# A change to a kernel

A Trainium2 kernel in Tile. Each change is traced through the code before it is run; then its result is given, and at the end why.

## The inputs

From the reference program:

~~~python
D_MODEL = 2048
BATCH = 1
SEQ = 512
DEPTH = 2
MIX_WIDTH = D_MODEL
EPS = 1e-6
BLOCK = 128
NEG = -1e30
SWA_WIDTH = MIX_WIDTH // 2
SWA_HEAD_DIM = 64
SWA_Q_HEADS = SWA_WIDTH // SWA_HEAD_DIM
SWA_KV_HEADS = 2
SWA_GROUP = SWA_Q_HEADS // SWA_KV_HEADS
WINDOW = 128
MLA_WIDTH = MIX_WIDTH - SWA_WIDTH
MLA_V_DIM = 128
MLA_HEADS = MLA_WIDTH // MLA_V_DIM
MLA_NOPE_DIM = 128
MLA_ROPE_DIM = 64
MLA_QK_DIM = MLA_NOPE_DIM + MLA_ROPE_DIM
Q_LORA_RANK = 384
KV_LORA_RANK = 256
ROPE_THETA = 10000.0
A_Q = SWA_Q_HEADS * SWA_HEAD_DIM
A_KV = SWA_KV_HEADS * SWA_HEAD_DIM
A_GATE = SWA_WIDTH
B_GATE = MLA_WIDTH
IN_WIDTH = A_Q + 2 * A_KV + A_GATE + Q_LORA_RANK + KV_LORA_RANK + MLA_ROPE_DIM + B_GATE
DEPTH_2 = 1
N_META = 16
SB_HEADS = 8
SB_HEAD_DIM = D_MODEL // 16
SB_WIDTH = SB_HEADS * SB_HEAD_DIM
POOL_WINDOWS = (2, 4, 8, 16)
POOL_GROUPS = len(POOL_WINDOWS)
POOL_WIDTH = D_MODEL // 2
POOL_GROUP_DIM = POOL_WIDTH // POOL_GROUPS
Q_BLOCK = 128
RMS_EPS = 1e-6
def setup_inputs(seed=0):
    out = dict(first_inputs(seed))
    for name, value in second_inputs(seed + 1).items():
        if name != "x":
            out[name + "_2"] = value
    return out
def setup_inputs(seed=0):
    import zlib
    import numpy as np
    out = dict(_drawn_inputs(seed))
    spreads = {}
    factors = {'attn_norm_g': 6.916,
     'swa_sinks': 3.745,
     'q_a_norm_g': 8.0,
     'kv_a_norm_g': 8.0,
     'meta_tokens_2': 4.388,
     'norm_gain_2': 5.622,
     'final_gain_2': 2.845}
    for name, (base, spread) in spreads.items():
        noise = np.random.default_rng([zlib.crc32(name.encode()), seed]).standard_normal(out[name].shape)
        drawn = base * np.exp(spread * noise) if base else spread * noise
        out[name] = __import__('jax').numpy.asarray(drawn.astype(out[name].dtype))
    for name, factor in factors.items():
        out[name] = (out[name] * factor).astype(out[name].dtype)
    return out
~~~

## The kernel

This version passes the check below. Parts that the changes do not touch are left out, as marked.

~~~python
import math
from collections import deque
from contextlib import ExitStack
import numpy as np
import concourse.bass as bass
import concourse.tile as tile
from concourse import mybir
from concourse.masks import make_identity
from concourse._compat import with_exitstack
F32 = mybir.dt.float32
F32R = mybir.dt.float32r
AF = mybir.ActivationFunctionType
ALU = mybir.AluOpType
AX = mybir.AxisListType
P = 128
S = 512
NB = S // P
DM = 2048
NC = DM // P
DEPTH = 2
EPS = 1e-6
NEG = -1e30
NM = 16
W = S + NM
HW_ = W // 2
NPAIR = 8
NHEAD = 8
SB = 8
MLA_SCALE = 192.0 ** -0.5
SB_SCALE = 128.0 ** -0.5
SLOPES = [2.0 ** (-8.0 * (h + 1) / 16.0) for h in range(16)]
POOL_W = (2, 4, 8, 16)
GRP = 3
NSLOT = 76
M2 = NM // 2
GPLAIN = 6
PRE = 4
EARLYT = 4
HEADS = {("ga", 0): 0, ("ga", 2): 1, ("ga", 4): 2, ("ga", 6): 3, ("pu", 1): 4, ("pu", 3): 5, ("pu", 5): 6, ("pu", 7): 7}
HN = S // 2
NPLAIN = 4
NSPILL = 8
SUMPAIRS = 38
NSIDE = 3
TP_WAIT = 4000
def _order1():
    seq = [("cq", 0), ("cq", 1), ("cq", 2), ("ckv", 0), ("ckv", 1), ("kr", 0)]
    for p in range(4):
        seq += [("pa", p), ("gb", 2 * p), ("pb", p), ("pc", p), ("gb", 2 * p + 1)]
    seq += [("ka", 0), ("va", 0), ("qa", 0)]
    for i in range(1, NPAIR):
        seq += [("qa", i), ("ga", i - 1)]
    return seq + [("ga", NPAIR - 1)]
def _order2():
    seq = [("gp", i) for i in range(8)]
    for g in range(4):
        seq += [("u", 2 * g), ("u", 2 * g + 1), ("k", 2 * g), ("k", 2 * g + 1), ("pw", g)]
    for kind, n in (("q", SB), ("v", SB), ("ma", NC), ("mp", NC), ("ga", SB), ("pu", NC), ("au", NC)):
        seq += [(kind, i) for i in range(n)]
    return seq
def _plain(kind, i):
    return kind == "ga" or kind == "gp" and i < GPLAIN
SEQ1 = _order1()
SEQ2 = _order2()
WCOLS = 1024
V_ATTN_G = 0
V_QA_G = V_ATTN_G + DEPTH * NC
V_KV_G = V_QA_G + DEPTH * 3
V_FIN1 = V_KV_G + DEPTH * 2
V_NORM2 = V_FIN1 + NC
V_PSC = V_NORM2 + NC
V_FIN2 = V_PSC + 8
V_SINK = V_FIN2 + NC
V_N = V_SINK + DEPTH * 16
C_COS = 0
C_SIN = C_COS + S
C_DELTA = C_SIN + S
C_DIAG = C_DELTA + 256
C_MASKB = C_DIAG + S
C_NTRI = C_MASKB + S
C_NTRIM = C_NTRI + P
C_NONE = C_NTRIM + P
C_WIN = C_NONE + P
C_ROWM = C_WIN + 240
C_N = C_ROWM + 8
@with_exitstack
def trunk_kernel(ctx, tc, xT, w_in, w_qkv, w_out, w_in2, w_pool, w_aup, w_pup, w_out2, metaT, vec, cst, outT):
    nc = tc.nc
    const = ctx.enter_context(tc.tile_pool(name="const", bufs=1))
    slots = ctx.enter_context(tc.tile_pool(name="slots", bufs=NSLOT))
    wp = ctx.enter_context(tc.tile_pool(name="wp", bufs=3))
    small = ctx.enter_context(tc.tile_pool(name="small", bufs=4))
    psum = ctx.enter_context(tc.tile_pool(name="psum", bufs=1, space=bass.MemoryType.PSUM))
    nc.scalar.preload_act_table_set("natural_log_exp_and_others")
    def slot(name, dt=F32, cols=S):
        t = slots.tile([P, W], dt, tag="s", name=name)
        return t[:, :cols]
    def ps_mm(name, cols=S):
        return psum.tile([P, S], F32, tag="mm", name=name, bufs=4)[:, :cols]
    def ps_at(name, cols=S):
        return psum.tile([P, S], F32, tag="at", name=name, bufs=4)[:, :cols]
    def f32(t):
        return t.bitcast(F32)
    def tt(out, a, b, op):
        nc.vector.tensor_tensor(out, a, b, op)
    def stt(out, a, s, b, op0, op1):
        nc.vector.scalar_tensor_tensor(out, a, s, b, op0, op1)
    def act(out, x, func, bias=0.0, scale=1.0, accum_out=None):
        if accum_out is None:
            nc.scalar.activation(out, x, func, bias=bias, scale=scale)
        else:
            nc.scalar.activation(out, x, func, bias=bias, scale=scale, accum_out=accum_out)
    def halves(t):
        return t.rearrange("p (h c) -> p h c", h=2)
    def real(t):
        return halves(t)[:, :, M2:]
    def split(src, name, cols=S, hi=None, lo=None):
        if hi is None:
            hi = slot(name + "h", F32R, cols)
            lo = slot(name + "l", F32R, cols)
        nc.scalar.copy(hi, src)
        tt(lo, src, f32(hi), ALU.subtract)
        return hi, lo
    clock = [0.0]
    def mm(out, a, b, start, stop, passes=1):
        clock[0] += passes * max(b.free_size() / 2.4, 53.0) + 3.0
        last_pe[0] = nc.tensor.matmul(out, a, b, start=start, stop=stop, skip_group_check=True).ins
    def transp(out, x):
        clock[0] += 110.0
        nc.tensor.transpose(out, x, ident)
    def mm3(out, ah, al, bh, bl, start, stop):
        mm(out, ah, bh, start, False)
        mm(out, ah, bl, False, False)
        mm(out, al, bh, False, stop)
    def mm2(out, a, bh, bl, start, stop):
        mm(out, a, bh, start, False)
        mm(out, a, bl, False, stop)
    vecs = const.tile([P, V_N], F32, name="vecs")
    nc.scalar.dma_start(vecs, vec)
    ident = const.tile([P, P], F32, name="ident")
    make_identity(nc, ident)
    ones = const.tile([P, P], F32, name="ones")
    nc.vector.memset(ones, 1.0)
    ones_r = const.tile([P, P], F32R, name="ones_r")
    nc.vector.tensor_copy(ones_r, ones)
    def vcol(i):
        return vecs[:, i:i + 1]
    wq = deque()
    wready = deque()
    def w_raw(src, n, tag="wr", bufs=3):
        raw = wp.tile([P, WCOLS], F32, tag=tag, name=tag, bufs=bufs)[:, :n]
        nc.sync.dma_start(raw, src)
        return raw
    def load_w_dma():
        src, n = wq.popleft()
        return w_raw(src, n), n
    wsd = tc.dram_tile([SUMPAIRS, 2, P, WCOLS + 16], F32, name="wsd")[:, :, :, :WCOLS]
    presum = deque()
    last_pe = [None, 0]
    def plan_sums(pairs):
        assert len(pairs) <= SUMPAIRS
        for p in range(0, len(pairs), 2):
            ops = []
            for k in range(p, min(p + 2, len(pairs))):
                a11, a12, a21, a22 = pairs[k]
                ops += [(wsd[k, 0], a21, 0), (wsd[k, 1], a21, 0)]
            for k in range(p, min(p + 2, len(pairs))):
                a11, a12, a21, a22 = pairs[k]
                ops += [(wsd[k, 0], a22, 1), (wsd[k, 1], a11, 1)]
            presum.extend(ops)
    def behind_pe(ins):
        tc.add_manual_dep(ins.ins, last_pe[0].name, mybir.DependencyInfo(
            mybir.DependencyClass.Sync, mybir.DependencyReason.DATA), reason="pace")
    def sum_step():
        dst, src, add = presum.popleft()
        kw = {"accum_op": ALU.add} if add else {}
        behind_pe(nc.gpsimd.dma_start(dst, src, **kw))
    def pair_steps(p, a11, a12, a21, a22, n):
        st = {}
        def raw(name, src, **kw):
            st[name] = w_raw(src, n, **kw)
            return st[name]
        def plus(name):
            tt(st["s"], st["s"], st[name], ALU.add)
            return st["s"]
        make = [lambda: raw("s", wsd[p, 0], tag="ws", bufs=2), lambda: raw("a11", a11), lambda: plus("a11"),
                lambda: raw("a12", a12), lambda: raw("s3", wsd[p, 1]), lambda: plus("a12"), lambda: raw("a22", a22)]
        return [(f, n) for f in make]
    def load_w_split(raw, n):
        hi = wp.tile([P, WCOLS], F32R, tag="wh", name="wh")[:, :n]
        lo = wp.tile([P, WCOLS], F32R, tag="wl", name="wl")[:, :n]
        nc.scalar.copy(hi, raw)
        tt(lo, raw, f32(hi), ALU.subtract)
        wready.append((hi, lo))
    def next_w():
        while len(wready) < 2 and wq:
            if callable(wq[0][0]):
                make, n = wq.popleft()
                load_w_split(make(), n)
            else:
                load_w_split(*load_w_dma())
            last_pe[1] += 1
            if last_pe[1] > 12 and last_pe[1] % 4 and presum:
                sum_step()
        return wready.popleft()
# ... lines 206 to 230 left out
    def start_side(g, delay=0.0):
        side.append([g, clock[0] + delay])
    def step(e):
        try:
            e[1] = clock[0] + (next(e[0]) or 0.0)
        except StopIteration:
            side.remove(e)
    def tick():
        for e in side[:NSIDE]:
            if e[1] <= clock[0]:
                step(e)
    def need(ready):
        while not ready():
            e = min(side[:NSIDE], key=lambda e: e[1])
            clock[0] = max(clock[0], e[1])
            step(e)
    def run_gemm(nu, nk, rhs, wide=False, group=1, n=S):
        g = gemm(group, nu, nk, rhs, wide, n)
        while True:
            try:
                next(g)
            except StopIteration as e:
                return e.value if wide or group > 1 else e.value[0]
            tick()
    def t_set(a, b, ra, rb):
        w = a[0].shape[1]
        n = w // 2
        lo, hi = slice(0, n), slice(n, w)
        t12, t34 = slot("t12", F32, w), slot("t34", F32, w)
        tt(t12[:, lo], ra[:, lo], ra[:, hi], ALU.subtract)
        tt(t34[:, lo], ra[:, hi], rb[:, hi], ALU.subtract)
        tt(t12[:, hi], rb[:, hi], t12[:, lo], ALU.add)
        tt(t34[:, hi], rb[:, lo], t12[:, hi], ALU.subtract)
        p12, p34 = split(t12, "t12", w), split(t34, "t34", w)
        def cut(p, sl):
            return p[0][:, sl], p[1][:, sl]
        return {"t1": cut(p12, lo), "t2": cut(p12, hi), "t3": cut(p34, lo), "t4": cut(p34, hi),
                "b11": cut(a, lo), "b21": cut(b, lo), "b22": cut(b, hi)}
    def run_pair(ts, nk, skip=0):
        n = ts[0]["t1"][0].shape[1] - skip
        z, x, y = ps_mm("z", n), ps_mm("x", n), ps_mm("y", n)
        def prod(ps, key, first, last):
            wh, wl = next_w()
            for k in range(nk):
                sl = slice(k * P, (k + 1) * P)
                bh, bl = ts[k][key]
                mm3(ps, wh[:, sl], wl[:, sl], bh[:, skip:], bl[:, skip:], first and k == 0, last and k == nk - 1)
                tick()
        prod(z, "t1", True, True)
        m = slot("m15", F32, 2 * n)
        m1, m5 = m[:, :n], m[:, n:]
        nc.scalar.copy(m5, z)
        prod(x, "b11", True, True)
        nc.scalar.copy(m1, x)
        prod(y, "t2", True, True)
        ab = slot("ab", F32, 2 * n)
        a, b = ab[:, :n], ab[:, n:]
        tt(a, m1, y, ALU.subtract)
        prod(x, "b21", False, True)
        prod(y, "t3", False, True)
        tt(b, y, m1, ALU.subtract)
        prod(z, "b22", False, True)
        prod(y, "t4", False, True)
        return x, (a, z), (y, m1), (b, m5)
    def pair_out(c, sc):
        w = sc.shape[1]
        n = w // 2
        t0, t1 = slot("c0", F32, w), slot("c1", F32, w)
        tt(t0[:, :n], c[0], sc[:, :n], ALU.mult)
        tt(t1[:, n:], c[3][0], c[3][1], ALU.subtract)
        tt(t0[:, n:], c[1][0], c[1][1], ALU.add)
        tt(t0[:, n:], t0[:, n:], sc[:, n:], ALU.mult)
        tt(t1[:, :n], c[2][0], c[2][1], ALU.subtract)
        tt(t1, t1, sc, ALU.mult)
        return t0, t1
    def rsqrt_m(out, m, n):
        t = slot("rs_t", F32, n)
        act(t, m, AF.Ln)
        act(out, t, AF.Exp, scale=-0.5)
        stt(t, out, -0.5, out, ALU.mult, ALU.mult)
        tt(t, t, m, ALU.mult)
        stt(out, t, 1.5, out, ALU.add, ALU.mult)
    def rsqrt_of(out, msum, inv_d, n):
        m = slot("rs_m", F32, n)
        nc.vector.tensor_scalar(m, msum, inv_d, EPS, op0=ALU.mult, op1=ALU.add)
        rsqrt_m(out, m, n)
    def colsum(parts, n=S):
        ah, al = parts
        ps = ps_at("csum", n)
        mm2(ps, ones_r, ah, al, True, True)
        return ps
    class SumSq:
        def __init__(self, name, cols=S):
            self.acc = None
            self.name = name
            self.cols = cols
        def add(self, x, n=None):
            q = slot(self.name + "q", F32, self.cols)
            act(q, x, AF.Square)
            if self.acc is None:
                self.acc = q
            else:
                nc.gpsimd.tensor_tensor(self.acc, self.acc, q, ALU.add)
    def gate_sigmoid(g, name):
        a = slot(name + "a")
        act(a, g, AF.Abs)
        act(a, a, AF.Exp, scale=-1.0)
        act(a, a, AF.Ln, bias=1.0)
        stt(a, g, 0.0, a, ALU.min, ALU.subtract)
        act(a, a, AF.Exp)
        return a
    def gate_silu(ps, r, name, eng=nc.gpsimd):
        g = slot(name + "g")
        tt(g, ps, r, ALU.mult)
        return silu(g, name, eng)
    def silu(g, name, eng=nc.gpsimd):
        a = gate_sigmoid(g, name)
        eng.tensor_tensor(g, g, a, ALU.mult)
        return g
    cos_t = slot("cos_t")
    sin_t = slot("sin_t")
    delta_t = slot("delta_t", F32, 256)
    diag_t = slot("diag_t")
    ident_r = const.tile([P, P], F32R, name="ident_r")
    nc.vector.tensor_copy(ident_r, ident)
    def load_consts1():
        nc.sync.dma_start(cos_t, cst[:, C_COS:C_COS + S])
        nc.sync.dma_start(sin_t, cst[:, C_SIN:C_SIN + S])
        nc.sync.dma_start(delta_t, cst[:, C_DELTA:C_DELTA + 256])
        nc.sync.dma_start(diag_t, cst[:, C_DIAG:C_DIAG + S])
    xrd = tc.dram_tile([P, NC, W], F32, name="xrd")
    xd = [tc.dram_tile([P, NC, S], F32, name=f"xd{i}") for i in range(2)]
    def split_g(x, g, name):
        hi = slot(name + "h", F32R)
        lo = slot(name + "l", F32R)
        nc.scalar.mul(hi, x, g)
        stt(lo, x, g, f32(hi), ALU.mult, ALU.subtract)
        return hi, lo
    def swa_prep(kf, vf, res):
        kz = []
        for kv in range(2):
# ... lines 372 to 374 left out
            off = slice(64 - kv * 64, 128 - kv * 64)
            split(kf[on], "", hi=h[on], lo=l[on])
            nc.scalar.copy(h[off], f32(h[on]))
            nc.scalar.copy(l[off], f32(l[on]))
# ... lines 379 to 385 left out
        for kv in range(2):
            v = slot(f"vz{kv}", F32R).rearrange("p (b c) -> p b c", c=P)
            on = slice(kv * 64, kv * 64 + 64)
            off = slice(64 - kv * 64, 128 - kv * 64)
            split(tv[:, :, on], "", hi=v[:, :, on], lo=v[:, :, off])
            vz.append(v)
        res["kz"], res["vz"] = kz, vz
    def swa_pair(i, qps, r, st, nsink, gate, ydst):
        qf = slot("qf")
        stt(qf, qps, 0.125, r, ALU.mult, ALU.mult)
        qs_t = []
        for kv in range(2):
            t = slot("qs", F32R)
            on = slice(kv * 64, kv * 64 + 64)
            off = slice(64 - kv * 64, 128 - kv * 64)
            split(qf[on], "", hi=t[on], lo=t[off])
            qs_t.append(t)
        al = slot("alibi")
        for kv in range(2):
            nc.gpsimd.tensor_scalar(al[:, kv * 256:(kv + 1) * 256], delta_t, -SLOPES[kv * 8 + i], None, op0=ALU.mult)
        yield 4500
        while "vz" not in st:
            yield 500
        kz, vz = st["kz"], st["vz"]
        nm = small.tile([P, 8], F32, tag="nm", name="nm")
        rs = small.tile([P, 8], F32, tag="rs", name="rs")
        es = small.tile([P, 8], F32, tag="es", name="es")
        pts = []
        for b in range(NB):
            sc = ps_at("sc")
            c0 = P if b == 0 else 0
            qs = slice(b * P, (b + 1) * P)
            ks = slice(max(b - 1, 0) * P, (b + 1) * P)
            pt = slot("p")
            for kv in range(2):
                kh, kl = kz[kv]
                js = slice(kv * 256 + c0, kv * 256 + 256)
                mm2(sc[:, js], qs_t[kv][:, qs], kh[:, ks], kl[:, ks], True, True)
            for kv in range(2):
                js = slice(kv * 256 + c0, kv * 256 + 256)
                j = 2 * b + kv
                nc.vector.tensor_tensor_reduce(pt[:, js], sc[:, js], al[:, js], -1.0, nsink[:, 2 * i + kv:2 * i + kv + 1],
                                               ALU.add, ALU.min, nm[:, j:j + 1])
                act(pt[:, js], pt[:, js], AF.Exp, bias=nm[:, j:j + 1], scale=-1.0, accum_out=rs[:, j:j + 1])
            pts.append(pt)
# ... lines 431 to 442 left out
        todo = []
        def pv(j, nq, th, tl, first):
            for kv in range(2):
                cs = slice(kv * nq * P, (kv + 1) * nq * P)
                mm2(o[kv][:, j * P:(j + nq) * P], vz[kv][:, j, :], th[:, cs], tl[:, cs], first, j == 3)
# ... lines 448 to 462 left out
        pv(*todo.pop())
        while ("a", i) not in gate:
            yield 500
        y = slot("ya")
        for kv in range(2):
# ... lines 468 to 470 left out
            tt(y[on], o[kv][on], y[on], ALU.add)
        nc.gpsimd.tensor_tensor(y, y, gate.pop(("a", i)), ALU.mult)
        ydst[8 + i] = y
    def lora_norm(pss, gcol, name, res):
        sq = SumSq(name + "s")
        for t in pss:
# ... lines 477 to 480 left out
        rc = slot(name + "r")
        rsqrt_of(rc, cs, 1.0 / (len(pss) * P), S)
        out = []
        for k, t in enumerate(pss):
            tt(t, t, rc, ALU.mult)
            out.append(split_g(t, vcol(gcol + k), f"{name}{k}"))
        res[name] = out
    def rope_of(ps, name):
        a = slot(name + "a")
        b = slot(name + "b")
        tt(a, ps, cos_t, ALU.mult)
        for q in range(4):
            src = slice(32 * q, 32 * q + 32)
            d = 32 * (q ^ 1)
            tt(b[d:d + 32], ps[src], sin_t[src], ALU.mult)
        nc.gpsimd.tensor_tensor(a, a, b, ALU.add)
        return a
    def mla_proj_a(cqn, ckvn, res):
        wh, wl = next_w()
        for hh in range(2):
            ps = ps_mm("qn")
            for k in range(3):
                sl = slice(hh * 384 + k * P, hh * 384 + (k + 1) * P)
                mm3(ps, wh[:, sl], wl[:, sl], *cqn[k], k == 0, k == 2)
            res["qn", hh] = split(ps, f"qn{hh}")
        ps = ps_mm("kn")
        for k in range(2):
            sl = slice(768 + k * P, 768 + (k + 1) * P)
            mm3(ps, wh[:, sl], wl[:, sl], *ckvn[k], k == 0, k == 1)
        res["kn", 0] = split(ps, "kn0")
    def mla_proj_b(cqn, ckvn, res):
        wh, wl = next_w()
        ps = ps_mm("qr")
# ... lines 514 to 517 left out
        for hh in range(2):
            t = slot(f"qrs{hh}", F32R)
            on = slice(64 * hh, 64 * hh + 64)
            off = slice(64 - 64 * hh, 128 - 64 * hh)
            split(qr[on], "", hi=t[on], lo=t[off])
            res["qr", hh] = t
        ps = ps_mm("kn")
# ... lines 525 to 527 left out
        res["kn", 1] = split(ps, "kn1")
    def mla_proj_c(ckvn, res):
        wh, wl = next_w()
        for bb in range(2):
            ps = ps_mm("v")
            for b2 in range(2):
                b = bb * 2 + b2
                ts = slice(b * P, (b + 1) * P)
                for k in range(2):
                    ch, cl = ckvn[k]
                    sl = slice(k * 256, (k + 1) * 256)
                    dst = ps[:, b2 * 256:(b2 + 1) * 256]
                    mm3(dst, ch[:, ts], cl[:, ts], wh[:, sl], wl[:, sl], k == 0, k == 1)
            res["v", bb] = split(ps, f"v{bb}")
    def mla_head(h, pr, kr, gate, ydst):
        hh = h % 2
# ... lines 544 to 547 left out
        nm = small.tile([P, 4], F32, tag="nm4", name="nm4")
        rs = small.tile([P, 4], F32, tag="rs4", name="rs4")
        pts = []
        for i in range(NB):
            n = (i + 1) * P
            sc = ps_at("msc")
            qs = slice(i * P, n)
            mm3(sc[:, :n], qh[:, qs], ql[:, qs], kh[:, :n], kl[:, :n], True, False)
            mm2(sc[:, :n], qr[:, qs], krh[:, :n], krl[:, :n], False, True)
            p = slot("mp")
            nc.vector.tensor_tensor_reduce(p[:, :n], sc[:, :n], diag_t[:, S - n:], -MLA_SCALE, 1e38, ALU.add, ALU.min,
                                           nm[:, i:i + 1])
            act(p[:, :n], p[:, :n], AF.Exp, bias=nm[:, i:i + 1], scale=-1.0, accum_out=rs[:, i:i + 1])
            nc.vector.reciprocal(rs[:, i:i + 1], rs[:, i:i + 1])
            nc.vector.tensor_tensor(p[:, :n], p[:, :n], rs[:, i:i + 1].to_broadcast([P, n]), ALU.mult)
            pts.append(p)
            yield 1200
        yield 2500
        o = ps_at("mo")
        todo = []
        def pv(js, offs, th, tl):
            for j in js:
                vh, vl = pr["v", j // 2]
                vs = slice((j % 2) * 256 + hh * P, (j % 2) * 256 + hh * P + P)
                cs = slice(offs[j], offs[j] + (NB - j) * P)
                mm3(o[:, j * P:], vh[:, vs], vl[:, vs], th[:, cs], tl[:, cs], j == 0, j == 2)
        for js in ((0,), (1, 3), (2,)):
# ... lines 575 to 583 left out
            tl = slot("mTl", F32R)
            split(tp[:, :off], "", hi=th[:, :off], lo=tl[:, :off])
            if todo:
                pv(*todo.pop())
            todo.append((js, offs, th, tl))
            yield TP_WAIT
        pv(*todo.pop())
        while ("b", h) not in gate:
            yield 500
        y = slot("yb")
        tt(y, o, gate.pop(("b", h)), ALU.mult)
        ydst[h] = y
    def grouped(w, t0, n):
        for u in range(2):
            for t in range(t0, t0 + n):
                wq.append((w[t, u], WCOLS))
    def plan():
        for lay in range(DEPTH):
            t = 0
            for kind, i in SEQ1:
                if kind == "pa":
                    wq.append((w_qkv[lay, i, :, 0:1024], 1024))
                elif kind == "pb":
                    wq.append((w_qkv[lay, i, :, 1024:1664], 640))
                elif kind == "pc":
                    wq.append((w_qkv[lay, i, :, 1664:2176], 512))
                elif kind == "cq":
                    if i == 0:
                        grouped(w_in[lay], 0, GRP)
                    t += 1
                else:
                    for u in range(2):
                        wq.append((w_in[lay, t, u], WCOLS))
                    t += 1
            grouped(w_out[lay], 0, GRP)
            for j in range(GRP, NC):
                for u in range(2):
                    wq.append((w_out[lay, j, u], WCOLS))
        t = 0
        pairs = []
        for kind, i in SEQ2:
            if kind == "pw":
                wq.append((w_pool[i], 512))
            elif kind == "au":
                wq.append((w_aup[i], WCOLS))
            elif kind == "pu":
                wq.append((w_pup[i], WCOLS))
            elif not _plain(kind, i):
                if i % 2 == 0:
                    blocks = (w_in2[t, 0], w_in2[t, 1], w_in2[t + 1, 0], w_in2[t + 1, 1])
                    wq.extend(pair_steps(len(pairs), *blocks, WCOLS))
                    pairs.append(blocks)
                t += 1
            else:
                for u in range(2):
                    wq.append((w_in2[t, u], WCOLS))
                t += 1
        grouped(w_out2, 0, GRP)
        for j in range(GRP, NPLAIN):
            for u in range(2):
                wq.append((w_out2[j, u], WCOLS))
        for j in range(NPLAIN, NC - 2, 2):
            blocks = (w_out2[j, 0], w_out2[j, 1], w_out2[j + 1, 0], w_out2[j + 1, 1])
            wq.extend(pair_steps(len(pairs), *blocks, WCOLS))
            pairs.append(blocks)
        for j in [NC - 2, NC - 1] * 2:
            for u in range(2):
                wq.append((w_out2[j, u], WCOLS))
        plan_sums(pairs)
    plan()
    k2 = {}
    def load_consts2():
        for name, src, n in (("maskB", C_MASKB, S), ("tri", C_NTRI, 2 * P), ("none", C_NONE, P), ("nwin", C_WIN, 240)):
            raw = slot("craw", F32, n)
            nc.gpsimd.dma_start(raw, cst[:, src:src + n])
            k2[name] = slot(name, F32R, n)
            nc.gpsimd.tensor_copy(k2[name], raw)
        for name in ("zwh", "zwl"):
            k2[name] = slot(name, F32R, 480)
            nc.gpsimd.memset(f32(k2[name]), 0.0)
        nc.gpsimd.dma_start(rowm, cst[:, C_ROWM:C_ROWM + 8])
    rowm = small.tile([P, 8], F32, tag="rowm", name="rowm", bufs=1)
    def layer(lay, h, rd, x_src, x_dst):
        nsink = small.tile([P, 16], F32, tag="nsink", name="nsink", bufs=2)
        nc.vector.tensor_scalar(nsink, vecs[:, V_SINK + 16 * lay:V_SINK + 16 * lay + 16], -1.0, None, op0=ALU.mult)
        hget = lambda c: h[c]
        def scaled(name, ps=None):
            if ps is None:
                ps = run_gemm(2, 8, hget)
            t = slot(name)
            tt(t, ps, rd["r"], ALU.mult)
            return t
        y = [None] * NC
        ys = [None] * NC
        def yget(c):
            if ys[c] is None:
                need(lambda: y[c] is not None)
                ys[c] = split(y[c], f"y{c}")
                y[c] = None
            return ys[c]
        gate = {}
        proj = {}
        st = {}
        ckv = []
        kr = ka = None
        for kind, i in SEQ1:
            if kind == "cq":
                if i == 0:
                    pss = run_gemm(2, 8, hget, group=GRP)
                    need(lambda: "r" in rd)
                    start_side(lora_norm([scaled("cq", ps) for ps in pss], V_QA_G + 3 * lay, "cqn", st))
            elif kind == "ckv":
                ckv.append(scaled("ckv"))
                if i == 1:
                    start_side(lora_norm(ckv, V_KV_G + 2 * lay, "ckvn", st))
            elif kind == "kr":
                kr = split(rope_of(scaled("krf"), "kr"), "krs")
            elif kind == "gb":
                gate["b", i] = gate_silu(run_gemm(2, 8, hget), rd["r"], "gb")
            elif kind == "pa":
                need(lambda: "cqn" in st and "ckvn" in st)
                proj[i] = {}
                mla_proj_a(st["cqn"], st["ckvn"], proj[i])
# ... lines 707 to 710 left out
            elif kind == "pc":
                pr = proj.pop(i)
                mla_proj_c(st["ckvn"], pr)
                for hh in range(2):
# ... lines 715 to 718 left out
                start_side(swa_prep(ka, scaled("vaf"), st))
            elif kind == "qa":
                yget(i)
                start_side(swa_pair(i, run_gemm(2, 8, hget), rd["r"], st, nsink, gate, y))
            elif kind == "ga":
                gate["a", i] = gate_silu(run_gemm(2, 8, hget), rd["r"], "ga")
        sq = SumSq("x")
        if lay == 1:
            sq2 = SumSq("xg")
        res = []
        for j in range(NC):
            xo = slot("xo")
            nc.sync.dma_start(xo, x_src[:, j, :])
            if j == 0:
                first = run_gemm(2, 8, yget, group=GRP)
            ps = first[j] if j < GRP else run_gemm(2, 8, yget)
            xn = slot("xn")
            tt(xn, ps, xo, ALU.add)
            nc.sync.dma_start(x_dst[:, j, :], xn)
            sq.add(xn)
            if lay == 0:
                res.append(split_g(xn, vcol(V_ATTN_G + NC * (lay + 1) + j), "h"))
            else:
                xg = slot("xg")
                nc.vector.tensor_scalar(xg, xn, vcol(V_FIN1 + j), None, op0=ALU.mult)
                sq2.add(xg)
                g2 = vcol(V_NORM2 + j)
                hi = slot("Xh", F32R, W)
                lo = slot("Xl", F32R, W)
                xr = slot("xr", F32, W)
                nc.scalar.mul(real(xr), halves(xg), g2)
                nc.scalar.mul(halves(xr)[:, :, :M2], halves(metas[:, j * NM:(j + 1) * NM]), g2)
                nc.scalar.dma_start(xrd[:, j, :], xr)
                nc.scalar.mul(real(hi), halves(xg), g2)
                stt(real(lo), halves(xg), g2, real(f32(hi)), ALU.mult, ALU.subtract)
                mt = halves(metas[:, j * NM:(j + 1) * NM])
                nc.scalar.mul(halves(hi)[:, :, :M2], mt, g2)
                stt(halves(lo)[:, :, :M2], mt, g2, halves(f32(hi))[:, :, :M2], ALU.mult, ALU.subtract)
                res.append((hi, lo))
        rn = {}
        def scales():
            parts = split(sq.acc, "cs")
            yield 6000
            r1 = slot("r", F32, S)
            if lay == 0:
                rsqrt_of(r1, colsum(parts), 1.0 / DM, S)
                rn["r"] = r1
                return
            parts2 = split(sq2.acc, "cs")
            partsm = split(metasq, "cs", NM)
            cs1 = colsum(parts)
            yield 1500
            cs2 = colsum(parts2)
            m = slot("m2")
            nc.vector.tensor_scalar(m, cs1, EPS / DM, EPS * EPS, op0=ALU.mult, op1=ALU.add)
            stt(m, cs2, 1.0 / DM, m, ALU.mult, ALU.add)
            sr = slot("sr")
            rsqrt_m(sr, m, S)
            sm = slot("sm", F32, NM)
            rsqrt_of(sm, colsum(partsm, NM), 1.0 / DM, NM)
            s = slot("sc2", F32, W)
            nc.scalar.copy(real(s), halves(sr))
            nc.scalar.copy(halves(s)[:, :, :M2], halves(sm))
            rn["s"], rn["sr"] = s, sr
            rsqrt_of(r1, cs1, 1.0 / DM, S)
            rn["r"] = r1
# ... lines 785 to 790 left out
        def x_load(c):
            xs.append(slot("xs"))
            nc.sync.dma_start(xs[c], xT[:, c, :])
        def x_use(c):
            h.append(split_g(xs[c], vcol(V_ATTN_G + c), "h"))
            q = slot("x0q")
            act(q, xs[c], AF.Square)
            squares.append(q)
# ... lines 799 to 823 left out
    def scale0():
        acc = squares[0]
        for n in range(1, NC):
            ins = nc.vector.tensor_tensor(acc, acc, squares[n], ALU.add)
            if n == 1:
                behind_pe(ins)
        squares.clear()
        parts = split(acc, "cs")
        yield 19000
        r = slot("r")
        rsqrt_of(r, colsum(parts), 1.0 / DM, S)
        rd["r"] = r
    start_side(scale0(), 12000)
    h, rd = layer(0, h, rd, xT, xd[0])
    metas = slot("metas", F32, NM * NC)
# ... lines 839 to 845 left out
    VM = slot("VM", F32, P)
    zM = slot("zM")
    RM = slot("RM")
    def softplus(z, name):
        t = slot(name, F32, z.shape[1])
        act(t, z, AF.Abs)
        act(t, t, AF.Exp, scale=-1.0)
        act(t, t, AF.Ln, bias=1.0)
        stt(t, z, 0.0, t, ALU.max, ALU.add)
        return t
    WHERE = {0: (0, 0), 1: (1, 0), 3: (1, 384), 2: (2, 0)}
    def sb_head(hd):
        raw = {}
# ... lines 859 to 868 left out
        raw = None
# ... lines 870 to 873 left out
        def region(j, frm=None):
            frm = j if frm is None else frm
            bk, c0 = WHERE[j]
            return bk, slice(c0 + (frm - j) * P, c0 + (NB - j) * P)
        def ks(j):
            return slice(token(j), token(j) + P)
# ... lines 880 to 911 left out
        def sp(j, frm=None):
            bk, sl = region(j, frm)
            return spt[bk][0][:, sl], spt[bk][1][:, sl]
# ... lines 915 to 943 left out
    def token(j):
        return M2 + j * P + (M2 if j >= NB // 2 else 0)
    def v_split(vf):
        tp = ps_mm("vt")
        for j in range(NB):
            transp(tp[:, j * P:(j + 1) * P], vf[:, token(j):token(j) + P])
        return split(tp, "v")
# ... lines 951 to 955 left out
    mgd = tc.dram_tile([P, NC, S], F32, name="mgd")
# ... lines 957 to 960 left out
    def o_gate(hd):
        return load(od[:, hd, :], "or"), load(gad[:, hd, :], "gar")
    def meta_final():
# ... lines 964 to 969 left out
        L = slot("Lm")
# ... lines 971 to 975 left out
        def v_rows(hd):
            mh = small.tile([P, 2 * P], F32R, tag="mh", name="mh", bufs=2)
            nc.vector.tensor_scalar(mh[:, :P], f32(vmh), rowm[:, hd:hd + 1], None, op0=ALU.mult)
            nc.vector.tensor_scalar(mh[:, P:], f32(vml), rowm[:, hd:hd + 1], None, op0=ALU.mult)
            return mh
# ... lines 981 to 1000 left out
    def pool_sums(uf, w):
        cur = uf
        n = 1
        lo_c = 0
        while n < w:
            lo_c += n
            t = slot("pl", F32, W)
            nc.gpsimd.tensor_tensor(t[:, lo_c:], cur[:, lo_c:], cur[:, lo_c - n:W - n], ALU.add)
            cur = t
            n *= 2
        return cur
    def pool_diff(cur, uf, w, res, i):
        yield 9000
        d = slot("pd")
        ins = nc.vector.scalar_tensor_tensor(d, cur[:, NM:], 1.0 / w, uf[:, NM:], ALU.mult, ALU.subtract)
        behind_pe(ins)
        res[i] = split(d, "pd")
    x2 = lambda c: X2[c]
    pooled = {}
    tset = []
    op = [None] * 8
    mg = {}
    def load(src, name, n=S, queue=nc.sync):
        t = slot(name, F32, n)
        queue.dma_start(t, src)
        return t
    def t_build(get, raw, w):
        ahead = {}
        def fetch(n):
            if n < 8:
                ahead[n] = [load(raw[:, c, :], "tr", w) for c in (n, n + 8)]
        fetch(len(tset))
        yield 3000
        while len(tset) < 8:
            n = len(tset)
            fetch(n + 1)
            tset.append(t_set(get(n), get(n + 8), *ahead.pop(n)))
            yield 6500
    def u_order(t):
        u = slot("uf", F32, W)
        nc.scalar.copy(halves(u[:, NM:]), real(t))
        nc.scalar.copy(halves(u[:, :NM]), halves(t)[:, :, :M2])
        return u
    def au_loads(i):
        return load(sgd[:, i, :], "sgl"), load(ypd[:, i, :], "ypl")
    def o_load(c):
        op[c] = split(load(opd[:, c, :], "ol"), f"o{c}")
    start_side(t_build(x2, xrd, W), 6000)
    for kind, i in SEQ2:
        if (kind, i) in HEADS:
            if kind == "ga" and i == 0:
                load_consts2()
                maskB, tri, none, nwin, zwh, zwl = (k2[n] for n in ("maskB", "tri", "none", "nwin", "zwh", "zwl"))
            start_side(sb_head(HEADS[kind, i]))
            if HEADS[kind, i] == SB - 1:
                start_side(meta_final())
        if kind == "pw":
            need(lambda: 2 * i + 1 in pooled)
            wh, wl = next_w()
            rhs = [pooled.pop(2 * i), pooled.pop(2 * i + 1)]
            for d in range(2):
                gp = load(gpd[:, 2 * i + d, :], "gpl")
                ps = ps_mm("pw")
                for k in range(2):
                    sl = slice(d * 256 + k * P, d * 256 + (k + 1) * P)
                    mm3(ps, wh[:, sl], wl[:, sl], *rhs[k], k == 0, k == 1)
                t = slot("mix")
                stt(t, ps, vcol(V_PSC + 2 * i + d), gp, ALU.mult, ALU.mult)
                nc.gpsimd.dma_start(opd[:, 2 * i + d, :], t)
        elif kind == "pu":
            gp = load(sgd[:, NC + i, :], "sgl", queue=nc.scalar)
            yp = slot("yp")
            tt(yp, run_gemm(1, 8, lambda c: op[c]), gp, ALU.mult)
            nc.gpsimd.dma_start(ypd[:, i, :], yp)
        elif kind == "au":
            if i == 0:
# ... lines 1077 to 1122 left out
    oa = None
    mget = lambda c: mg[c]
    acc = None
    hss = []
    def hs_load(j):
        hs = slot("hs")
        nc.sync.dma_start(hs, xd[1][:, j, :])
        stt(hs, hs, vcol(V_FIN1 + j), rd["r"], ALU.mult, ALU.mult)
        hss.append(hs)
    hsd = tc.dram_tile([P, NSPILL, S], F32, name="hsd")
    def square_gain(j, hs, n):
        q = slot("oq", F32, n)
        act(q, hs, AF.Square)
        nc.scalar.mul(hs, hs, vcol(V_FIN2 + j))
        return q
    def finish(j, ps, sl, n):
        hs = hss[j][:, sl]
        tt(hs, ps, hs, ALU.add)
        return square_gain(j, hs, n)
    def tile_done(j, q):
        if acc is not None:
            nc.gpsimd.tensor_tensor(acc, acc, q, ALU.add)
        if j < NSPILL:
            nc.gpsimd.dma_start(hsd[:, j, :], hss[j])
            hss[j] = None
        return q if acc is None else acc
    start_side(t_build(mget, mgd, S))
    full = slice(0, S)
    lo, hi = slice(0, HN), slice(HN, S)
    for j in range(NPLAIN):
        hs_load(j)
        if j == 0:
            first = run_gemm(2, 8, mget, group=GRP)
        q = finish(j, first[j] if j < GRP else run_gemm(2, 8, mget), full, S)
        acc = tile_done(j, q)
    need(lambda: len(tset) == 8)
    for j in range(NPLAIN, NC - 2, 2):
        hs_load(j)
        hs_load(j + 1)
        c = run_pair(tset, 8)
        tt(hss[j][:, lo], c[0], hss[j][:, lo], ALU.add)
        for d, h, k, op in ((0, hi, 1, ALU.add), (1, lo, 2, ALU.subtract), (1, hi, 3, ALU.subtract)):
            t = hss[j + d][:, h]
            for at, (x, f) in enumerate(zip(c[k], (ALU.add, op))):
                if f == ALU.add:
                    tt(t, x, t, ALU.add)
                else:
                    tt(t, t, x, ALU.subtract)
        for d in range(2):
            acc = tile_done(j + d, square_gain(j + d, hss[j + d], S))
    tset = None
    for j in range(NSPILL):
        hss[j] = slot("hs")
        nc.sync.dma_start(hss[j], hsd[:, j, :])
    hs_load(NC - 2)
    hs_load(NC - 1)
    HS = HN
    def scale_out(sl, qs):
        yield 2500
        cs = ps_at("csum", HS)
        for n, q in enumerate([acc[:, sl]] + qs):
            mm(cs, ones, q, n == 0, n == 2, 4)
        r3 = slot("r3", F32, HS)
        rsqrt_of(r3, cs, 1.0 / DM, HS)
        for j in range(0, NC, 2):
            o = slot("out")
            for d in range(2):
                t = hss[j + d][:, sl]
                eng = nc.gpsimd if (j + d) % 3 == 1 else nc.vector
                eng.tensor_tensor(o[:, d * HS:(d + 1) * HS], t, r3, ALU.mult)
            nc.sync.dma_start(outT[:, j:j + 2, sl], o.rearrange("p (d n) -> p d n", d=2))
    for hf in range(2):
        sl = slice(hf * HS, (hf + 1) * HS)
        qs = [finish(j, run_gemm(2, 8, lambda c: (mg[c][0][:, sl], mg[c][1][:, sl]), n=HS), sl, HS)
              for j in (NC - 2, NC - 1)]
        start_side(scale_out(sl, qs))
    need(lambda: not side)
def _consts():
# ... lines 1201 to 1204 left out
    cos, sin = np.cos(ang), np.sin(ang)
    c[:, C_COS:C_COS + S] = np.tile(cos, (4, 1))
# ... lines 1207 to 1222 left out
def _tiles(w, rows=None):
    K, M = w.shape
    nk = min(K // P, 8)
    a = w.reshape(K // (nk * P), nk, P, M // P, P).transpose(3, 0, 2, 1, 4)
    return a.reshape(M // P, K // (nk * P), P, nk * P)
def _cols(v):
    return np.asarray(v).reshape(-1, P).T
_PAIR = np.concatenate([np.r_[i * 64:(i + 1) * 64, (i + 8) * 64:(i + 9) * 64] for i in range(NPAIR)])
def _in_cols():
    base = dict(zip(("qa", "ka", "va", "ga", "cq", "ckv", "kr", "gb"), np.cumsum([0, 1024, 128, 128, 1024, 384, 256, 64])))
    cols = []
    for kind, i in SEQ1:
        if kind in ("qa", "ga"):
            cols.append(base[kind] + _PAIR[i * P:(i + 1) * P])
        elif kind == "kr":
            cols.append(base[kind] + np.arange(P) % 64)
        elif kind in base:
            cols.append(base[kind] + i * P + np.arange(P))
    return np.concatenate(cols)
def _in2_cols():
    base = dict(zip(("q", "k", "v", "ga", "u", "gp", "ma", "mp"),
                    np.cumsum([0, 1024, 1024, 1024, 1024, 1024, 1024, 2048])))
    return np.concatenate([base[kind] + i * P + np.arange(P) for kind, i in SEQ2 if kind in base])
def _qkv_pack(wq, wkv):
    def kc(w):
        return w.reshape(-1, P, w.shape[1]).transpose(1, 0, 2).reshape(P, -1)
    out = []
    for p in range(4):
        h0, h1 = 2 * p, 2 * p + 1
        qn = [kc(wq[:, h * 192:h * 192 + 128]) for h in (h0, h1)]
        kn = [kc(wkv[:, h * 256:h * 256 + 128]) for h in (h0, h1)]
        qr = kc(np.concatenate([wq[:, h * 192 + 128:(h + 1) * 192] for h in (h0, h1)], 1))
        v = kc(np.concatenate([wkv[:, h * 256 + 128:(h + 1) * 256] for h in (h0, h1)], 1))
        out.append(np.concatenate([qn[0], qn[1], kn[0], qr, kn[1], v], 1))
    return np.stack(out)
def kernel(**inputs):
# ... lines 1259 to 1268 left out
        "w_out": np.stack([_tiles(a["w_out"][l][out_rows]) for l in range(DEPTH)]),
# ... lines 1270 to 1282 left out
    for name, v in host.items():
        v = np.ascontiguousarray(v)
        arrays[f"in_{name}"] = v
        args.append(nc.dram_tensor(f"in_{name}", v.shape, F32, kind="ExternalInput").ap())
    out = nc.dram_tensor("out_0", (P, NC, S), F32, kind="ExternalOutput").ap()
# ... lines 1288 to 1293 left out
~~~

## The check

Each version is built for the chip and then run in the instruction-level simulator with its race detector on. The run must end, and the outputs must be finite and agree with the reference within bounds. A version can fail by a data race, a semaphore race, a deadlock, NaN or inf, wrong values, a read of memory that it has not written, or a refusal by the build. The simulator fills memory that was never written with NaN and refuses most reads of bytes that still belong to an earlier tile. Tile gives a tile its slot at its first write; tiles of one tag take their slots in the order in which the code first writes them, while other ready work may be reordered; a deadlock over slots is found when the kernel is built.

## Change 1, to the kernel above

~~~diff
--- before.py
+++ after.py
@@ -31,7 +31,7 @@
 SLOPES = [2.0 ** (-8.0 * (h + 1) / 16.0) for h in range(16)]
 POOL_W = (2, 4, 8, 16)
 GRP = 3
-NSLOT = 76
+NSLOT = 72
 M2 = NM // 2
 GPLAIN = 6
 PRE = 4
@@ -40,7 +40,7 @@
 HN = S // 2
 NPLAIN = 4
 NSPILL = 8
-SUMPAIRS = 38
+SUMPAIRS = 48
 NSIDE = 3
 TP_WAIT = 4000
 def _order1():
@@ -303,6 +303,34 @@
         tt(t1[:, :n], c[2][0], c[2][1], ALU.subtract)
         tt(t1, t1, sc, ALU.mult)
         return t0, t1
+    def load(src, name, n=S, queue=nc.sync):
+        t = slot(name, F32, n)
+        queue.dma_start(t, src)
+        return t
+    def t_build(ts, get, raw, w):
+        ahead = {}
+        def fetch(n):
+            if n < 8:
+                ahead[n] = []
+                for c in (n, n + 8):
+                    get(c)
+                    ahead[n].append(load(raw[:, c, :], "tr", w))
+        fetch(len(ts))
+        yield 3000
+        while len(ts) < 8:
+            n = len(ts)
+            fetch(n + 1)
+            ts.append(t_set(get(n), get(n + 8), *ahead.pop(n)))
+            yield 6500
+    def add_pair(c, t0, t1):
+        lo, hi = slice(0, HN), slice(HN, S)
+        tt(t0[:, lo], c[0], t0[:, lo], ALU.add)
+        for t, k, op in ((t0[:, hi], 1, ALU.add), (t1[:, lo], 2, ALU.subtract), (t1[:, hi], 3, ALU.subtract)):
+            tt(t, c[k][0], t, ALU.add)
+            if op == ALU.add:
+                tt(t, c[k][1], t, ALU.add)
+            else:
+                tt(t, t, c[k][1], ALU.subtract)
     def rsqrt_m(out, m, n):
         t = slot("rs_t", F32, n)
         act(t, m, AF.Ln)
@@ -347,18 +375,16 @@
         a = gate_sigmoid(g, name)
         eng.tensor_tensor(g, g, a, ALU.mult)
         return g
-    cos_t = slot("cos_t")
-    sin_t = slot("sin_t")
-    delta_t = slot("delta_t", F32, 256)
-    diag_t = slot("diag_t")
+    k1 = {}
     ident_r = const.tile([P, P], F32R, name="ident_r")
     nc.vector.tensor_copy(ident_r, ident)
     def load_consts1():
-        nc.sync.dma_start(cos_t, cst[:, C_COS:C_COS + S])
-        nc.sync.dma_start(sin_t, cst[:, C_SIN:C_SIN + S])
-        nc.sync.dma_start(delta_t, cst[:, C_DELTA:C_DELTA + 256])
-        nc.sync.dma_start(diag_t, cst[:, C_DIAG:C_DIAG + S])
+        for name, src, n in (("cos", C_COS, S), ("sin", C_SIN, S), ("delta", C_DELTA, 256), ("diag", C_DIAG, S)):
+            k1[name] = slot(name, F32, n)
+            nc.sync.dma_start(k1[name], cst[:, src:src + n])
     xrd = tc.dram_tile([P, NC, W], F32, name="xrd")
+    hrd = tc.dram_tile([P, NC, S], F32, name="hrd")
+    yd = [tc.dram_tile([P, NC, S], F32, name=f"yd{i}") for i in range(2)]
     xd = [tc.dram_tile([P, NC, S], F32, name=f"xd{i}") for i in range(2)]
     def split_g(x, g, name):
         hi = slot(name + "h", F32R)
@@ -402,7 +428,7 @@
             qs_t.append(t)
         al = slot("alibi")
         for kv in range(2):
-            nc.gpsimd.tensor_scalar(al[:, kv * 256:(kv + 1) * 256], delta_t, -SLOPES[kv * 8 + i], None, op0=ALU.mult)
+            nc.gpsimd.tensor_scalar(al[:, kv * 256:(kv + 1) * 256], k1["delta"], -SLOPES[kv * 8 + i], None, op0=ALU.mult)
         yield 4500
         while "vz" not in st:
             yield 500
@@ -488,11 +514,11 @@
     def rope_of(ps, name):
         a = slot(name + "a")
         b = slot(name + "b")
-        tt(a, ps, cos_t, ALU.mult)
+        tt(a, ps, k1["cos"], ALU.mult)
         for q in range(4):
             src = slice(32 * q, 32 * q + 32)
             d = 32 * (q ^ 1)
-            tt(b[d:d + 32], ps[src], sin_t[src], ALU.mult)
+            tt(b[d:d + 32], ps[src], k1["sin"][src], ALU.mult)
         nc.gpsimd.tensor_tensor(a, a, b, ALU.add)
         return a
     def mla_proj_a(cqn, ckvn, res):
@@ -555,7 +581,7 @@
             mm3(sc[:, :n], qh[:, qs], ql[:, qs], kh[:, :n], kl[:, :n], True, False)
             mm2(sc[:, :n], qr[:, qs], krh[:, :n], krl[:, :n], False, True)
             p = slot("mp")
-            nc.vector.tensor_tensor_reduce(p[:, :n], sc[:, :n], diag_t[:, S - n:], -MLA_SCALE, 1e38, ALU.add, ALU.min,
+            nc.vector.tensor_tensor_reduce(p[:, :n], sc[:, :n], k1["diag"][:, S - n:], -MLA_SCALE, 1e38, ALU.add, ALU.min,
                                            nm[:, i:i + 1])
             act(p[:, :n], p[:, :n], AF.Exp, bias=nm[:, i:i + 1], scale=-1.0, accum_out=rs[:, i:i + 1])
             nc.vector.reciprocal(rs[:, i:i + 1], rs[:, i:i + 1])
@@ -598,6 +624,7 @@
             for t in range(t0, t0 + n):
                 wq.append((w[t, u], WCOLS))
     def plan():
+        pairs = []
         for lay in range(DEPTH):
             t = 0
             for kind, i in SEQ1:
@@ -616,11 +643,18 @@
                         wq.append((w_in[lay, t, u], WCOLS))
                     t += 1
             grouped(w_out[lay], 0, GRP)
-            for j in range(GRP, NC):
+            w = w_out[lay]
+            for j in range(GRP, NPLAIN):
                 for u in range(2):
-                    wq.append((w_out[lay, j, u], WCOLS))
+                    wq.append((w[j, u], WCOLS))
+            for j in range(NPLAIN, NC - 2, 2):
+                blocks = (w[j, 0], w[j, 1], w[j + 1, 0], w[j + 1, 1])
+                wq.extend(pair_steps(len(pairs), *blocks, WCOLS))
+                pairs.append(blocks)
+            for j in range(NC - 2, NC):
+                for u in range(2):
+                    wq.append((w[j, u], WCOLS))
         t = 0
-        pairs = []
         for kind, i in SEQ2:
             if kind == "pw":
                 wq.append((w_pool[i], 512))
@@ -678,6 +712,7 @@
         def yget(c):
             if ys[c] is None:
                 need(lambda: y[c] is not None)
+                nc.gpsimd.dma_start(yd[lay][:, c, :], y[c])
                 ys[c] = split(y[c], f"y{c}")
                 y[c] = None
             return ys[c]
@@ -726,35 +761,58 @@
         if lay == 1:
             sq2 = SumSq("xg")
         res = []
-        for j in range(NC):
-            xo = slot("xo")
-            nc.sync.dma_start(xo, x_src[:, j, :])
-            if j == 0:
-                first = run_gemm(2, 8, yget, group=GRP)
-            ps = first[j] if j < GRP else run_gemm(2, 8, yget)
-            xn = slot("xn")
-            tt(xn, ps, xo, ALU.add)
+        rawd, w = (hrd, S) if lay == 0 else (xrd, W)
+        def tile_done(j, xn):
             nc.sync.dma_start(x_dst[:, j, :], xn)
             sq.add(xn)
+            raw = slot("raw", F32, w)
             if lay == 0:
-                res.append(split_g(xn, vcol(V_ATTN_G + NC * (lay + 1) + j), "h"))
+                nc.scalar.mul(raw, xn, vcol(V_ATTN_G + NC + j))
             else:
                 xg = slot("xg")
                 nc.vector.tensor_scalar(xg, xn, vcol(V_FIN1 + j), None, op0=ALU.mult)
                 sq2.add(xg)
                 g2 = vcol(V_NORM2 + j)
-                hi = slot("Xh", F32R, W)
-                lo = slot("Xl", F32R, W)
-                xr = slot("xr", F32, W)
-                nc.scalar.mul(real(xr), halves(xg), g2)
-                nc.scalar.mul(halves(xr)[:, :, :M2], halves(metas[:, j * NM:(j + 1) * NM]), g2)
-                nc.scalar.dma_start(xrd[:, j, :], xr)
-                nc.scalar.mul(real(hi), halves(xg), g2)
-                stt(real(lo), halves(xg), g2, real(f32(hi)), ALU.mult, ALU.subtract)
-                mt = halves(metas[:, j * NM:(j + 1) * NM])
-                nc.scalar.mul(halves(hi)[:, :, :M2], mt, g2)
-                stt(halves(lo)[:, :, :M2], mt, g2, halves(f32(hi))[:, :, :M2], ALU.mult, ALU.subtract)
-                res.append((hi, lo))
+                nc.scalar.mul(real(raw), halves(xg), g2)
+                nc.scalar.mul(halves(raw)[:, :, :M2], halves(metas[:, j * NM:(j + 1) * NM]), g2)
+            if lay == 1 or j < NC - 2:
+                nc.scalar.dma_start(rawd[:, j, :], raw)
+            if j >= NC - 2:
+                res.append(split(raw, "h", w))
+        ts = []
+        start_side(t_build(ts, yget, yd[lay], S))
+        xos = {}
+        def xo_load(j):
+            xos[j] = load(x_src[:, j, :], "xo")
+        def plain_out(j, ps):
+            xo = xos.pop(j)
+            tt(xo, ps, xo, ALU.add)
+            tile_done(j, xo)
+        for j in range(GRP):
+            xo_load(j)
+        for j, ps in enumerate(run_gemm(2, 8, yget, group=GRP)):
+            plain_out(j, ps)
+        for j in range(GRP, NPLAIN):
+            xo_load(j)
+            plain_out(j, run_gemm(2, 8, yget))
+        need(lambda: len(ts) == 8)
+        for j in range(NPLAIN, NC - 2, 2):
+            xo_load(j)
+            xo_load(j + 1)
+            c = run_pair(ts, 8)
+            t0, t1 = xos.pop(j), xos.pop(j + 1)
+            add_pair(c, t0, t1)
+            tile_done(j, t0)
+            tile_done(j + 1, t1)
+        c = t0 = t1 = None
+        ts = None
+        for j in range(NC - 2, NC):
+            xo_load(j)
+            for k in (range(8) if j == NC - 2 else range(8, NC - 2)):
+                res.append(split(load(rawd[:, k, :], "rr", w), "h", w))
+            plain_out(j, run_gemm(2, 8, yget))
+        if lay == 0:
+            load_consts1()
         rn = {}
         def scales():
             parts = split(sq.acc, "cs")
@@ -1020,22 +1078,6 @@
     tset = []
     op = [None] * 8
     mg = {}
-    def load(src, name, n=S, queue=nc.sync):
-        t = slot(name, F32, n)
-        queue.dma_start(t, src)
-        return t
-    def t_build(get, raw, w):
-        ahead = {}
-        def fetch(n):
-            if n < 8:
-                ahead[n] = [load(raw[:, c, :], "tr", w) for c in (n, n + 8)]
-        fetch(len(tset))
-        yield 3000
-        while len(tset) < 8:
-            n = len(tset)
-            fetch(n + 1)
-            tset.append(t_set(get(n), get(n + 8), *ahead.pop(n)))
-            yield 6500
     def u_order(t):
         u = slot("uf", F32, W)
         nc.scalar.copy(halves(u[:, NM:]), real(t))
@@ -1045,7 +1087,7 @@
         return load(sgd[:, i, :], "sgl"), load(ypd[:, i, :], "ypl")
     def o_load(c):
         op[c] = split(load(opd[:, c, :], "ol"), f"o{c}")
-    start_side(t_build(x2, xrd, W), 6000)
+    start_side(t_build(tset, x2, xrd, W), 6000)
     for kind, i in SEQ2:
         if (kind, i) in HEADS:
             if kind == "ga" and i == 0:
@@ -1146,7 +1188,7 @@
             nc.gpsimd.dma_start(hsd[:, j, :], hss[j])
             hss[j] = None
         return q if acc is None else acc
-    start_side(t_build(mget, mgd, S))
+    start_side(t_build(tset, mget, mgd, S))
     full = slice(0, S)
     lo, hi = slice(0, HN), slice(HN, S)
     for j in range(NPLAIN):
@@ -1160,14 +1202,7 @@
         hs_load(j)
         hs_load(j + 1)
         c = run_pair(tset, 8)
-        tt(hss[j][:, lo], c[0], hss[j][:, lo], ALU.add)
-        for d, h, k, op in ((0, hi, 1, ALU.add), (1, lo, 2, ALU.subtract), (1, hi, 3, ALU.subtract)):
-            t = hss[j + d][:, h]
-            for at, (x, f) in enumerate(zip(c[k], (ALU.add, op))):
-                if f == ALU.add:
-                    tt(t, x, t, ALU.add)
-                else:
-                    tt(t, t, x, ALU.subtract)
+        add_pair(c, hss[j], hss[j + 1])
         for d in range(2):
             acc = tile_done(j + d, square_gain(j + d, hss[j + d], S))
     tset = None
~~~

### Trace

1. The diff in order:
- `NSLOT` 76 to 72: pool `slots`, tag "s". `SUMPAIRS` 38 to 48: first dim of `wsd`.
- `load` and `t_build(ts, get, raw, w)` move to the top, and `add_pair` is new there; `t_build` now calls `get(c)` before loading.
- `cos_t`, `sin_t`, `delta_t`, `diag_t` become `k1[...]`, allocated inside `load_consts1`; four readers are renamed.
- New DRAM tiles `hrd` and `yd[0..1]`.
- `plan()`: `pairs` now starts before the layers; `w_out` tiles 4..13 become pair steps.
- `yget` also stores `y[c]` to `yd[lay]`.
- The layer's output loop is rewritten: plain tiles 0..3, pairs 4..13, plain 14 and 15. Scaled rows go to `hrd` or `xrd` and are reloaded into `res`. `load_consts1()` runs again after layer 0.
- Later `t_build` calls and the last pair loop use the new helpers.

2. `SUMPAIRS`. `range(NPLAIN, NC - 2, 2)` gives 4, 6, 8, 10, 12: five pairs per layer, ten for two layers. With the former 38 the count is 48, which meets `assert len(pairs) <= SUMPAIRS`. The weight queue matches the consumer: `grouped` for 3 tiles, tile 3 plain, five times seven steps, tiles 14 and 15 plain. Seven steps serve seven `prod` calls: t1, b11, t2, b21, t3, b22, t4 against s, a11, plus, a12, s3, plus, a22. Order agrees.

3. Are the first sums written before they are read? SEQ1 loads per layer: cq 6, ckv 4, kr 2, pa/pb/pc 12, gb 16, ka and va 4, qa 16, ga 16, which is 76. From load 13 on, three of every four loads call `sum_step()`, so about 48 ops are issued before layer 0's output stage. Layer 0's pairs need 5 * 4 = 20. The reads of `wsd` are traced after the writes, and the DMA writes and reads of a DRAM tile are tracked. No unwritten read.

4. `k1`. Is any name read before it is written? `load_consts1` is called first in left-out lines (799 to 823), not visible here. The second call is after layer 0's last gemm. All sixteen `y` entries have been taken by `yget` at that point, so every user of layer 0's `k1["diag"]` and `k1["delta"]` has been traced; layer 1 then reads the new tiles. The second load rewrites the same constants, so values are unaffected.

5. `yd`. `yget(c)` stores `y[c]` and then splits it. `fetch(n)` runs `get(c)` and only then `load(raw[:, c, :])`. For c = 0 the store was traced at `qa` 0; for c = 8 it is traced in `get(8)` or earlier. The store precedes the load in the trace and Tile places the wait, so a stale read is excluded.

6. Can `t_build` step itself? `get(c)` may enter `need`, which picks from `side[:NSIDE]`, possibly the running generator. That needs `y[c] is None` at the fetch. Fetch 0 wants y[0] and y[8], both finished heads. Fetch 7 wants y[15] and comes about 6 * 6500 clock units after the first set. The group gemm over 16 chunks of three tiles, about 30000 units, itself needs y[15] in its second half. The body of `gemm` is left out, so exact timing cannot be shown; the printed pacing points away from reentry.

7. Slots in the pair stage of layer 1: `ys` 32, `ts` 8 * 4 = 32, two `xo`, `m15`, `ab`, `sq.acc`, `sq2.acc`, `metas`: 71. If `metasq` takes a slot it is 72, equal to `NSLOT`. Is anything blocked? `m15` and `ab` end in `add_pair`, so `q`, `raw` and `xg` of `tile_done` reuse them, and a third slot returns when `q` has been added to `acc`. Each allocation waits only on earlier work. Lines 839 to 845 are left out, so another long-lived tile there cannot be excluded; the visible sum fits, with no spare.

8. `add_pair`. k = 1: t0 high plus `a` plus `z`; k = 2: t1 low plus `y` minus `m1`; k = 3: t1 high plus `b` minus `m5`. Same arithmetic as the removed loop. Each `tt` has at most one PSUM input, which respects the Trainium skill's limit of one PSUM tensor input per VectorE instruction.

9. PSUM: `run_pair` holds three "mm" banks of four; `t_build` takes none. `add_pair` reads z, x and y before the next pair's tiles reuse them, ordered by Tile.

10. `res`: in which order is it filled? Before the change, `res.append` ran once per j, so `res[c]` was channel tile c. The new appends are in two places. In `tile_done`: `if j >= NC - 2: res.append(split(raw, "h", w))`. In the last loop: `for k in (range(8) if j == NC - 2 else range(8, NC - 2)): res.append(...)`, followed by `plain_out(j, ...)`, which calls `tile_done(j, xo)`.
 - Tiles 0..13: `tile_done` appends nothing; the length is 0.
 - j = 14: the inner loop appends tiles 0..7 at indices 0..7. Then `plain_out(14)` appends tile 14 at index 8.
 - j = 15: the inner loop appends tiles 8..13 at indices 9..14. Then `plain_out(15)` appends tile 15 at index 15.
 So `res` holds 0..7, 14, 8, 9, 10, 11, 12, 13, 15.

11. Does some reader undo that order? The main line does `h, rd = layer(0, h, rd, xT, xd[0])`, and in layer 1 `hget = lambda c: h[c]` feeds `run_gemm(2, 8, hget)`. The weights come from `_tiles`, which keeps K in natural order: `reshape(K // (nk * P), nk, P, ...)`. Neither it nor the host packing is changed. Chunk c = 8 of layer 1's projections therefore multiplies weight rows 1024..1151 with channels of tile 14, and chunk 9 multiplies rows 1152..1279 with tile 8. Seven of sixteen chunks, indices 8 to 14, are mismatched.

12. Layer 1's result has the same shuffle. `t_build(tset, x2, xrd, W)` with n = 0 pairs `get(8)`, which holds tile 14 provided `X2` is that list (its binding is in left-out lines), with `xrd[:, 8, :]`, which holds tile 8, so the Strassen sums would mix unrelated rows too. The sums of squares `sq` and `sq2` do not depend on the order, so the scales stay finite. All shapes match, all bytes are written: hrd 0..13 are stored before they are reloaded, and tiles 14 and 15 come from SBUF. Nothing turns into NaN from the shuffle itself.

13. Weighing. The shuffled `res` is certain on every schedule and gives large, finite errors in layer 1 and after. A slot deadlock at build would be met earlier, but it needs a tile that the printed lines do not show; reentry in `t_build` is possible only if a head is very late. The forecast is that the version builds and runs, and that its outputs disagree with the reference.

Verdict before the run: it gives wrong values (chance of passing: 4 in 100).

### Result

The version deadlocked.

~~~text
DeadlockException: Deadlock detected!
Tile ws_12123 (needed by I-12124, InstDMACopy from kernel.py::152) is waiting for a slot of tag 'ws' (without tag= or offset=, a tile's tag is its name) of pool 'wp' (bufs=2); all of that tag's slots are held by ws_11573, ws_11864.
Tile wh_8619 (needed by I-8621, InstTensorCopy from kernel.py::192) is waiting for a slot of tag 'wh' (without tag= or offset=, a tile's tag is its name) of pool 'wp' (bufs=3); all of that tag's slots are held by wh_8427, wh_8484, wh_8548.
Tile wr_8736 (needed by I-8737, InstDMACopy from kernel.py::152) is waiting for a slot of tag 'wr' (without tag= or offset=, a tile's tag is its name) of pool 'wp' (bufs=3); all of that tag's slots are held by wr_8617, wr_8664, wr_8706.
Tile mTh_8477 (needed by I-8479, InstTensorCopy from kernel.py::121) is waiting for a slot of tag 's' of pool 'slots' (bufs=72); all of that tag's slots are held by ckvn0h_7137, ckvn0l_7138, ckvn1h_7142, ckvn1l_7143, cos_6674, cqn0h_6972, cqn0l_6973, cqn1h_6977, cqn1l_6978, cqn2h_6982, cqn2l_6983, delta_6678, diag_6680, gbg_8165, gbg_8416, hh_6443, hh_6449, hh_6455, hh_6461, hh_6467, hh_6473, hh_6479, hh_6485, hh_6559, hh_6567, hh_6573, hh_6579, hh_6585, hh_6591, hh_6597, hh_6670, hl_6444, hl_6450, hl_6456, hl_6462, hl_6468, hl_6474, hl_6480, hl_6486, hl_6560, hl_6568, hl_6574, hl_6580, hl_658 [cut]
If the tiles on a line above must be live at the same time, raise bufs= for their tag or give some of them another tag.
  line 1323, in kernel: with tile.TileContext(nc) as tc, tc.manual_schedule(engines={mybir.EngineType.PE}):
~~~

## Trying a fix

The mTh_8477 line says that `th` of an `mla_head` in layer 0 finds all 72 slots of tag "s" held. The printed holders include the h splits, three cqn and two ckvn splits, two gbg, and cos_6674, delta_6678 and diag_6680; the list is cut. The change set `NSLOT` to 72, but `k1` still takes four slots while layer 0's projections and heads run, as `cos_t`, `sin_t`, `delta_t` and `diag_t` did with 76. No printed line shrinks this phase. Step 7 counted only layer 1's pair stage. The wh, wr and ws waits likely follow, because PE order stops at the head. The repair needs the four slots back; the same pool passed with 76. Separately, step 10 holds: `res` needs filling by channel index.

~~~diff
--- before.py
+++ after.py
@@ -32,5 +32,5 @@
 POOL_W = (2, 4, 8, 16)
 GRP = 3
-NSLOT = 72
+NSLOT = 76
 M2 = NM // 2
 GPLAIN = 6
@@ -761,5 +761,5 @@
         if lay == 1:
             sq2 = SumSq("xg")
-        res = []
+        res = [None] * NC
         rawd, w = (hrd, S) if lay == 0 else (xrd, W)
         def tile_done(j, xn):
@@ -779,5 +779,5 @@
                 nc.scalar.dma_start(rawd[:, j, :], raw)
             if j >= NC - 2:
-                res.append(split(raw, "h", w))
+                res[j] = split(raw, "h", w)
         ts = []
         start_side(t_build(ts, yget, yd[lay], S))
@@ -810,5 +810,5 @@
             xo_load(j)
             for k in (range(8) if j == NC - 2 else range(8, NC - 2)):
-                res.append(split(load(rawd[:, k, :], "rr", w), "h", w))
+                res[k] = split(load(rawd[:, k, :], "rr", w), "h", w)
             plain_out(j, run_gemm(2, 8, yget))
         if lay == 0:
~~~

With 76 slots the projection and head phases of both layers have the pool that carried the same tiles before. The SBUF pools then match the version that passed, so space should suffice. Layer 1's pair stage counts about 72, and its last tile about 71, below 76. Indexing `res` restores channel order for layer 1 and `X2`. The remaining risk is an overlap of `t_build` with late heads, or a long-lived tile in left-out lines; both seem smaller than the margin. Chance of passing: 84 in 100.

The patched version passed the check.

The run confirms that 76 slots cure the build's deadlock; the patched version was not run on a chip. The pair stages and reloads stay, and only the lowered slot count is given up. The `res` hunks were not tested alone. "in layer 0" is wrong: the `hh` ids fall into groups of 8, 1, 6 and 1 before `cos_6674`, the fill order of layer 0's output loop, so the head is layer 1's.

## Why change 1 failed

The rule that decides the case: the tiles of one tag that are live together in code order must fit its `bufs`, unless other ready work can be reordered to free a slot. It comes from the message's wait for tag 's'.

The count belongs to layer 1's projections and heads. The residents are `h` 32, `cqn` 6, `ckvn` 4, the `k1` tables 4, `krs` 2, `r` 1, `metas` 1, `metasq` 1, together 51. One projection adds `qn` 4, `kn` 4, `qr` 2 and `v` 4, making 65. Two gates and the heads' `mp` tiles come on top, though not all of these are live at once. With the finished heads' `yb` tiles they likely fill the 72 slots that `mTh` finds held. The exact holders are likely, not shown.

Before the change, four more slots protected this phase. The savings of the rewritten output stage free nothing in it.

A second rule, which no run tested alone: a list read by channel index has to end up in channel order.

On a chip. The build stops while the instructions are being ordered, so no program exists and nothing reaches a chip.

The trace in hindsight. Step 7 went wrong. It summed slots only for "the pair stage of layer 1", and took the rewritten loop as the place where 72 would bind. No step summed layer 1's `pa`/`pb`/`pc` and `mla_head` phase.

Step 4 checked `k1` for values and left out its cost: the second `load_consts1()` puts four tables back for exactly that phase. Step 13's claim that a slot deadlock "needs a tile that the printed lines do not show" is false, and so is its forecast that the version builds and runs.

The shuffle of steps 10 and 11 is real, and the order of the `hh` ids agrees with it. Its wrong values were not run, since the build stopped first. The patched version does not have it: it writes `res[j]` and `res[k]`.

To carry over. When a change lowers a shared pool's `bufs`, add up the live tiles in every phase that uses the tag, above all the phases the change leaves as they were, because savings made in a rewritten stage free nothing elsewhere.
